# A change to a kernel

A Trainium2 kernel in raw Bass. Each change is traced through the code before it is run; then its result is given, and at the end why.

## The inputs

From the reference program:

~~~python
D_MODEL = 2048
BATCH = 1
SEQ = 512
DEPTH = 1
DEC_BATCH = 8
DEC_SEQ = 8
PAST_LEN = 2048
PAGE_SIZE = 128
A_WINDOWS = (128, 512, 2048)
A_DILATIONS = (1, 4, 16)
A_GROUPS = 3
A_HEADS = 8
A_HEAD_DIM = 128
A_WIDTH = A_HEADS * A_HEAD_DIM
A_QBLOCK = 128
ATT_SCALE = A_HEAD_DIM ** -0.5
SSM_D_INNER = D_MODEL
SSM_HEAD_DIM = 64
SSM_HEADS = SSM_D_INNER // SSM_HEAD_DIM
SSM_GROUPS = 8
SSM_D_STATE = 128
SSM_CONV_W = 4
SSM_CHUNK = 128
SSM_CONV_DIM = SSM_D_INNER + 2 * SSM_GROUPS * SSM_D_STATE
QKV_WIDTH = A_GROUPS * A_WIDTH
IN_SPLITS = (QKV_WIDTH, QKV_WIDTH, QKV_WIDTH, A_WIDTH, SSM_D_INNER, SSM_CONV_DIM, SSM_HEADS, D_MODEL, D_MODEL)
IN_WIDTH = sum(IN_SPLITS)
NORM_EPS = 1e-6
kernel_name = "hybrid_dilated_attn_ssd_step"
_drawn_inputs = setup_inputs
def setup_inputs(seed: int = 0) -> dict:
    key = jax.random.key(seed)
    ks = jax.random.split(key, 24)
    f32 = jnp.float32
    def nrm(k, shape, s):
        return jax.random.normal(k, shape, f32) * s
    wb = [min(w, PAST_LEN) for w in A_WINDOWS]
    kv_shape = lambda n: (DEPTH, DEC_BATCH, n, 2, A_HEADS, A_HEAD_DIM)
    dt0 = jnp.exp(jax.random.uniform(ks[15], (DEPTH, SSM_HEADS), f32, np.log(1e-3), np.log(1e-1)))
    return {
        "x_prompt": nrm(ks[0], (BATCH, SEQ, D_MODEL), 1.0),
        "x_sample": nrm(ks[1], (DEC_BATCH, DEC_SEQ, D_MODEL), 1.0),
        "cache_a_w128": nrm(ks[2], kv_shape(wb[0]), 1.0),
        "cache_a_w512": nrm(ks[3], kv_shape(wb[1]), 1.0),
        "cache_a_w2048": nrm(ks[4], kv_shape(wb[2]), 1.0),
        "state_conv": nrm(ks[5], (DEPTH, DEC_BATCH, SSM_CONV_W - 1, SSM_CONV_DIM), 1.0),
        "state_ssm": nrm(ks[6], (DEPTH, DEC_BATCH, SSM_HEADS, SSM_HEAD_DIM, SSM_D_STATE), 0.1),
        "c_prompt": nrm(ks[7], (BATCH, D_MODEL), 1.0),
        "c_sample": nrm(ks[8], (DEC_BATCH, D_MODEL), 1.0),
        "w_ada": nrm(ks[9], (DEPTH, D_MODEL, 3 * D_MODEL), 0.2 * D_MODEL ** -0.5),
        "b_ada": nrm(ks[10], (DEPTH, 3 * D_MODEL), 0.01),
        "g_pre": 1.0 + nrm(ks[11], (DEPTH, D_MODEL), 0.05),
        "g_post": 1.0 + nrm(ks[12], (DEPTH, D_MODEL), 0.05),
        "w_in": nrm(ks[13], (DEPTH, D_MODEL, IN_WIDTH), D_MODEL ** -0.5),
        "conv_w": nrm(ks[14], (DEPTH, SSM_CONV_W, SSM_CONV_DIM), SSM_CONV_W ** -0.5),
        "conv_b": nrm(ks[16], (DEPTH, SSM_CONV_DIM), 0.01),
        "dt_bias": dt0 + jnp.log(-jnp.expm1(-dt0)),
        "a_log": jnp.log(jax.random.uniform(ks[17], (DEPTH, SSM_HEADS), f32, 1.0, 16.0)),
        "d_skip": 1.0 + nrm(ks[18], (DEPTH, SSM_HEADS), 0.05),
        "g_ssm": 1.0 + nrm(ks[19], (DEPTH, SSM_D_INNER), 0.05),
        "w_o_a": nrm(ks[20], (DEPTH, A_WIDTH, D_MODEL), A_WIDTH ** -0.5),
        "w_o_b": nrm(ks[21], (DEPTH, SSM_D_INNER, D_MODEL), SSM_D_INNER ** -0.5),
        "w_o": nrm(ks[22], (DEPTH, D_MODEL, D_MODEL), D_MODEL ** -0.5),
    }
def setup_inputs(seed=0):
    import zlib
    import numpy as np
    out = dict(_drawn_inputs(seed))
    spreads = {}
    factors = {'g_post': 8.0, 'conv_b': 3.402, 'd_skip': 8.0, 'g_ssm': 8.0, 'w_o_a': 4.46}
    for name, (base, spread) in spreads.items():
        noise = np.random.default_rng([zlib.crc32(name.encode()), seed]).standard_normal(out[name].shape)
        drawn = base * np.exp(spread * noise) if base else spread * noise
        out[name] = __import__('jax').numpy.asarray(drawn.astype(out[name].dtype))
    for name, factor in factors.items():
        out[name] = (out[name] * factor).astype(out[name].dtype)
    return out
~~~

## The kernel

This version passes the check below. Parts that the changes do not touch are left out, as marked.

~~~python
from contextlib import ExitStack
import concourse.bass as bass
from concourse import mybir
F32 = mybir.dt.float32
F32R = mybir.dt.float32r
ACT = mybir.ActivationFunctionType
ALU = mybir.AluOpType
AX = mybir.AxisListType.X
ds = bass.ds
P = 128
D = 2048
KT = D // P
SEQ = 512
NB = 8
# ... lines 15 to 17 left out
NSEQ = 1 + NB
GROUPS = ((128, 1), (512, 4), (2048, 16))
H = 8
E = 128
AW = H * E
# ... lines 23 to 67 left out
class Mem:
# ... lines 69 to 75 left out
    def sem(self, name):
# ... lines 77 to 79 left out
        self.sems.append(self.nc.alloc_semaphore(name=name))
# ... lines 81 to 88 left out
UNITS = ([("q", g, h) for g in (2, 1, 0) for h in range(H)]
# ... lines 90 to 102 left out
NADA = 2 * KT
NGATE = KT
KA = AW // P
EARLY = (6, 12)
INSIDE = len(EARLY)
# ... lines 108 to 114 left out
SLOT_OF = {entry: NADA + i if i >= INSIDE else EARLY[i] for i, entry in enumerate(STREAM)}
ENTRY = {s: entry for entry, s in SLOT_OF.items()}
ENTRY.update({s: ("a", n) for n, s in enumerate(ADA_SLOT)})
SLOT, BEFORE, LOADS = [], [], []
# ... lines 119 to 185 left out
OG = 4
# ... lines 187 to 197 left out
def phase_all(nc, A, S):
    with ExitStack() as ctx:
# ... lines 200 to 202 left out
        raw = m.sb("w_raw", [P, 3, KT, P])
# ... lines 204 to 209 left out
        side = m.sb("side", [P, 18432])
        acc = [m.ps(f"acc{i}", (P, 2, 512)) for i in range(2)]
        ps_t, ps_w, ps_s = m.ps("ps_t"), m.ps("ps_w"), m.ps("ps_s", (P, 1024))
# ... lines 213 to 244 left out
        x = side[:, 0:5 * D].rearrange("p (t d) -> p t d", t=5)
        sq = side[:, 5 * D:6 * D]
        cact = side[0:NSEQ, 5 * D:6 * D]
        crow = side[0:NSEQ, 6 * D:7 * D]
        vrows = side[0:112, 14336:14464]
        cwrows = side[:, 14464:14592]
        mod = side[:, 14592:14880].rearrange("p (k s) -> p k s", s=2 * NSEQ)
        c32 = side[:, 14944:15456].rearrange("p (k s) -> p k s", s=32)
        part = side[:, 15456:15712].rearrange("p (a n) -> p a n", a=2)
        pick = side[:, 15712:15712 + NSEQ]
        hF = ev
        fourth = side[:, 15744:15744 + D].rearrange("p (k n) -> p k n", n=P)
        def ada_sums(n):
            col = 512 * (n % 2) + 256
            return ps_s[:, col:col + NSEQ]
        def slot(s):
# ... lines 261 to 266 stand in the diff
        og = side[:, 6144:8192].rearrange("p (a t e) -> p a t e", a=2, t=NT)
        qn = side[:, 2048:4096].rearrange("p (a t e) -> p a t e", a=2, t=NT)
        sc = side[:, 8192:9824].rearrange("p (t g r) -> p t g r", t=NT, g=3)
        sn = side[:, 8192:8288].rearrange("p (t g r) -> p t g r", t=NT, g=3)
        snf = side[:, 8192:8288].rearrange("p (t r) -> p t r", t=NT)
# ... lines 272 to 294 left out
        spare = raw[:, 2, :, :].rearrange("p k n -> p (k n)")
# ... lines 296 to 332 left out
        X, Y, Z = (ps_t, ps_w), ps_s[:, 0:512], ps_s[:, 512:1024]
        outs = [side[:, D * t:D * (t + 1)] for t in range(5)]
        gpost, gateP, gateS = (side[:, D * i:D * (i + 1)] for i in (5, 6, 7))
        xT = ([raw[:, i, :, :].rearrange("p k n -> p (k n)") for i in range(3)]
              + [side[:, 16384:18432], gpost])
        fstat = small[:, 0:15].rearrange("p (t a) -> p t a", a=3)
        fsum = vec[:, 0:5 * OG].rearrange("p (t a) -> p t a", a=OG)
        o_stage, junk = ev[:, 0, 0:512], ev[:, 1, 0:512]
        o_banks = [ps_t[:, :], ps_w[:, :], Y, Z] + [acc[(O0 - 1) % 2][:, i, :] for i in range(2)]
# ... lines 342 to 346 left out
        c_in, v_in, x_in, const_in = sems("c_in", "v_in", "x_in", "const_in")
        w_in, ra_in = sems("w_in0", "w_in1", "w_in2", "w_in3"), sems("ra_in0", "ra_in1", "ra_in2")
        c_act, c_t, v_t, set_up, pool_set = sems("c_act", "c_t", "v_t", "set_up", "pool_set")
        part_c, part_t = sems("part_c", "part_t")
        ada_used, sq_done, root_done, rstd_done, x_scaled = sems("ada_used", "sq_done", "root_done", "rstd_done", "x_scaled")
        mod_done, h_t, h_m, h_f, a_in, a_hi, a_lo = *sems("mod_done", "h_t", "h_m", "h_f"), sems("a_in0", "a_in1", "a_in2", "a_in3"), *sems("a_hi", "a_lo")
        gate_d, gate_out = sems("gate_d", "gate_out")
# ... lines 354 to 385 left out
        def after(eng, sem, n):
            if n > 0:
                eng.wait_ge(sem, n)
        def free_bank(eng, u):
# ... lines 390 to 393 left out
            elif KINDS[u] == "B":
# ... lines 395 to 398 left out
        def _(sp):
            def slot_free(s):
                kind, n = ENTRY[BEFORE[s]]
                if kind == "a":
                    sp.wait_ge(ada_used, n + 1)
# ... lines 404 to 411 left out
                else:
                    sp.wait_ge(ada_used, NADA + n + 1)
            def weights(u):
                s, kind = SLOT_OF["u", u], KINDS[u]
                slot_free(s)
                slot, n = raw[:, SLOT[s], :, :].rearrange("p k n -> p (k n)"), UNITS[u][2]
                if kind == "t":
                    sp.dma_start(raw[:, SLOT[s], :, 0:SH], A["w_dt_t"].rearrange("p (k n) -> p k n", n=SH)).then_inc(w_in[SLOT[s]], 16)
                elif kind == "A":
                    sp.dma_start(slot[:, 0:KA * P], A["w_o_a_t"][n]).then_inc(w_in[SLOT[s]], 16)
                    sp.dma_start(slot[:, KA * P:KA * P + TOK], S["projT"][COL_R + n * P:COL_R + (n + 1) * P, :]).then_inc(ra_in[SLOT[s]], 16)
                elif kind in "BO":
                    sp.dma_start(slot, A["w_o_b_t" if kind == "B" else "w_o_t"][n]).then_inc(w_in[SLOT[s]], 16)
                else:
                    n = unit_cols(u)[0]
                    n = n // P if n < COL_DT else (n - SH) // P
                    sp.dma_start(slot, A["w_in_t"][n]).then_inc(w_in[SLOT[s]], 16)
            sp.dma_start(crow[0:1, :], A["c_prompt"]).then_inc(c_in, 16)
            sp.dma_start(crow[1:NSEQ, :], A["c_sample"]).then_inc(c_in, 16)
# ... lines 431 to 437 left out
            for n in range(NADA):
                s = ADA_SLOT[n]
                for u in range(INSIDE):
                    if EARLY[u] == s - 1:
                        weights(u)
                if s >= PSLOTS:
                    slot_free(s)
                sp.dma_start(slot(s).rearrange("p k n -> p (k n)"), A["w_ada_t"][(n % 2) * KT + n // 2]).then_inc(w_in[SLOT[s]], 16)
            sp.dma_start(causal[:, :], A["causal"]).then_inc(const_in, 16)
# ... lines 447 to 453 stand in the diff
                                 S["rows"][0, :, gi].rearrange("p t e -> p (t e)")).then_inc(q_in[a], 16)
            def key_chunk(j):
                if j >= 2:
                    sp.wait_ge(d_mul, FIRST[j - 1])
# ... lines 458 to 468 left out
                if j >= 2:
                    sp.wait_ge(d_mul, NGR + FIRST[j - 1])
                s, c = DCHUNKS[j]
                sp.dma_start(kd[:, j % 2, :], A["vals_t"][s, c]).then_inc(d_in[j % 2], 16)
            def decode_loads(half):
                if half == KEYS0 - 3:
                    sp.wait_ge(smp_out, LAST_OUT[H - 1])
                    sp.wait_ge(h_t, KT)
                    sp.dma_start(maskd, A["mask_dec"].rearrange("p (t g r) -> p t g r", t=NT, g=3)).then_inc(const_in, 16)
                    query_rows(2, 0)
                if half == 38:
                    sp.wait_ge(smp_out, LAST_OUT[2 * H - 1])
                    query_rows(1, 1)
                for j in range(NCH):
                    if half == KEYS0 + grain_half(FIRST[j]) - 1:
                        key_chunk(j)
# ... lines 485 to 559 left out
            def state_rows(g):
                after(sp, ev_s, 16 * g)
# ... lines 562 to 564 left out
            def log_decays(g, i):
                _, t0, n = SORDER[i]
                after(sp, d4, 7 * g + (0, 0, 3, 4, 5)[i])
# ... lines 568 to 587 left out
            def ssm_loads(g, o):
# ... lines 589 to 593 left out
                if o == 3:
                    sp.wait_ge(sel_c, g + 1)
                    for dst, rows in ((A["p_conv"][0].rearrange("b k c -> (b k) c"), slice(0, 3)),
                                      (A["s_conv"][0].rearrange("b k c -> (b k) c"), slice(3, 27))):
# ... lines 598 to 626 left out
            def out_loads(half):
# ... lines 628 to 643 left out
                for n in range(KT):
                    if half == 2 * (B0 + n) - 1:
# ... lines 646 to 648 left out
                        after(sp, mr_d, 2 * (n - 2) + 1)
                        sp.dma_start(mix[:, n, :], S["maT"][n * P:(n + 1) * P, :]).then_inc(mr_in[n % 2], 16)
                        sp.dma_start(rbs[:, n % KA, :], S["projT"][COL_R + D + n * P:COL_R + D + (n + 1) * P, :]).then_inc(mr_in[n % 2], 16)
                if half == 2 * O0 + 4:
                    sp.wait_ge(a_lo, SPLIT_M + 2 * KT)
                    sp.wait_ge(gate_out, 16)
                    sp.dma_start(gpost, A["g_post"][0:1, :].to_broadcast((P, D))).then_inc(fin_in, 16)
                    sp.dma_start(gateP, S["gate"][0:1, :].to_broadcast((P, D))).then_inc(fin_in, 16)
                    for b in range(NB):
                        sp.dma_start(gateS[b * NT:(b + 1) * NT, :], S["gate"][b + 1:b + 2, :].to_broadcast((NT, D))).then_inc(fin_in, 16)
            def seen(u):
                lag = 8 if u < NGATE + 3 else 6 if u < A0 + 2 else 2 if u < A0 + 4 else 4
                return max(0, 2 * min(u, NGATE + 3) - 4, 2 * u - lag)
            for u in range(NU + 4):
                if INSIDE <= u < NU:
                    weights(u)
                if INSIDE <= u < INSIDE + NGATE:
                    gate_weights(u - INSIDE)
                if u == 1:
                    sp.wait_ge(h_t, KT)
                    sp.wait_ge(c_act, 1)
                    sp.dma_start(bgate, A["b_ada"][0:1, 2 * D:3 * D].to_broadcast((NSEQ, D))).then_inc(const_in, 16)
# ... lines 671 to 677 stand in the diff
                    dt_loads(half)
                    for g in range(SG):
                        if half == 2 * UNIT["x", g, 0]:
                            state_rows(g)
# ... lines 682 to 698 left out
            for part in range(2):
                cols = slice(part * D // 2, (part + 1) * D // 2)
                sp.wait_ge(f_d, 5 + part)
                sp.dma_start(A["y_prompt"][0, 3 * P:4 * P, cols], outs[3][:, cols]).then_inc(f_out, 16)
# ... lines 703 to 707 left out
        def _(pool):
# ... lines 709 to 716 left out
            def ssm(g, o):
                if o == 4:
                    pool.wait_ge(bt, 5 * g + 1)
                    after(pool, sn_t, 4 * g)
# ... lines 721 to 725 left out
                if o in (6, 12):
# ... lines 727 to 729 left out
                    for hh in range(2):
                        rows = slice(64 * hh, 64 * hh + 64)
# ... lines 732 to 735 left out
            def weights_low(u):
                cols = unit_cols(u)[1]
# ... lines 738 to 740 left out
                for part in range(2):
                    ks = slice(part * kt // 2, (part + 1) * kt // 2)
                    pool.wait_ge(hi, 2 * u + 1 + part)
                    dst = wh[:, u % 2, ks, SH:2 * SH] if KINDS[u] == "t" else wl[:, u % 2, ks, 0:cols]
                    nc.gpsimd.tensor_tensor(dst, raw[:, SLOT[s], ks, 0:cols],
                                            wh[:, u % 2, ks, 0:cols].bitcast(F32), ALU.subtract).then_inc(lo, 1)
# ... lines 747 to 763 left out
        def _(act_e):
# ... lines 765 to 778 left out
            nc.scalar.activation(root[:, 0:4], ssq[:, 0:4], ACT.Sqrt, bias=eps, scale=1.0 / D).then_inc(root_done, 1)
            nc.scalar.activation(root[0:SAMP, 4:5], ssq[0:SAMP, 4:5], ACT.Sqrt, bias=eps[0:SAMP, :], scale=1.0 / D).then_inc(root_done, 1)
# ... lines 781 to 783 left out
            def high(u):
                s, cols, kt = SLOT_OF["u", u], unit_cols(u)[1], depth(u)
                act_e.wait_ge(w_in[SLOT[s]], 16 * (LOADS[s]))
                if u >= 2:
                    act_e.wait_ge(used, u - 1)
                for part in range(2):
                    ks = slice(part * kt // 2, (part + 1) * kt // 2)
                    nc.scalar.activation(wh[:, u % 2, ks, 0:cols], raw[:, SLOT[s], ks, 0:cols], ACT.Copy).then_inc(hi, 1)
            def store_rows(u):
# ... lines 793 to 801 left out
                if kind == "v":
                    cols = slice(gi * AW + h * E, gi * AW + (h + 1) * E)
                    act_e.dma_start(S["kvtok"][:, cols].rearrange("(t p) e -> p t e", p=P), tokst[:, 0:4, :]).then_inc(tok_out, 16)
# ... lines 805 to 830 left out
            def store_unit(u):
# ... lines 832 to 850 left out
                nc.scalar.activation(ev[0:cols, c, :].rearrange("p (a n) -> p a n", a=2), banks, func).then_inc(evac, 1)
                if STORED[u]:
                    act_e.wait_ge(evac, EVACS[u])
                    t = SEQ if kind in "qk" else TOK
                    act_e.dma_start(S["projT"][col:col + cols, 0:t], ev[0:cols, c, 0:t]).then_inc(stored[c], 16)
# ... lines 856 to 859 left out
            def attention(half):
# ... lines 861 to 864 left out
                if at := step_of(half, 2):
# ... lines 866 to 869 left out
                    nc.scalar.activation(pT, ps_s[:, 0:768].rearrange("p (x q) -> p x q", x=6), ACT.Copy).then_inc(at_pc, 1)
# ... lines 871 to 980 left out
            def last_square(t):
                i, n = FIN.index(t), P if t < 4 else SAMP
                act_e.wait_ge(sq_done, 5 + 5 * (OG - 1) + i)
                act_e.wait_ge(o_c, 5 * (OG - 1) + i + 1)
                nc.scalar.activation(junk[0:n, :], o_bank(OG - 1, t), ACT.Square, accum_out=fsum[0:n, t, OG - 1:OG]).then_inc(sq_done, 1)
                act_e.wait_ge(f_sum, i + 2)
                nc.scalar.activation(fstat[0:n, t, 1:2], fstat[0:n, t, 0:1], ACT.Sqrt, bias=eps[0:n, :], scale=1.0 / D).then_inc(root_done, 1)
# ... lines 988 to 993 left out
            for u in range(NU):
# ... lines 995 to 1038 left out
                if 0 <= group < OG - 1:
# ... lines 1040 to 1044 left out
        def _(pe):
            pe.wait_ge(c_act, 1)
            for k in range(KT):
                mm = nc.tensor.transpose(ps_t[:, k * NSEQ:(k + 1) * NSEQ], cact[:, k * P:(k + 1) * P], ident[0:NSEQ, 0:NSEQ])
            mm.then_inc(c_t, 1)
            pe.wait_ge(set_up, 2)
            def vectors():
                pe.wait_ge(v_in, 80)
                nc.tensor.transpose(ps_w[:, 0:112], vrows, ident[0:112, 0:112])
                nc.tensor.transpose(ps_w[:, 128:256], cwrows, ident[:, :]).then_inc(v_t, 1)
            def partial_sums(src, n):
                for k in range(KT):
                    q = 32 * (k % 4)
                    mm = nc.tensor.matmul(ps_s[q:q + 32, (n % 2) * 512:(n % 2) * 512 + P], c32[:, k, :], slot(src)[:, k, :],
                                          start=(k < 4), stop=(k >= KT - 4))
                mm.then_inc(ada_used, 1)
            def both_halves(u, k):
                c, cols, last = u % 2, unit_cols(u)[1], depth(u) - 1
                if u < INSIDE and k == 0:
                    pe.wait_ge(lo, 2 * u + 2)
                pe.wait_ge(a_lo, FIRST_LOW.get(u, 0) + k + 1)
                for part in range(2):
                    out = acc[c][0:cols, part, 0:HALF]
                    high, low = operand(u, k, slice(part * HALF, (part + 1) * HALF))
                    nc.tensor.matmul(out, wh[:, c, k, 0:cols], high, start=(k == 0), stop=False)
                    nc.tensor.matmul(out, wh[:, c, k, 0:cols], low, start=False, stop=False)
                    mm = nc.tensor.matmul(out, wl[:, c, k, 0:cols], high, start=False, stop=(k == last))
                return mm
            def modulation(n):
                s = ADA_SLOT[n]
                pe.wait_ge(w_in[SLOT[s]], 16 * LOADS[s])
                if n >= 2:
                    pe.wait_ge(mod_done, n - 1)
                partial_sums(s, n)
            def feature_sums(n):
                pe.wait_ge(part_c, n + 1)
                if n == 0:
                    pe.wait_ge(set_up, 8)
                nc.tensor.matmul(ada_sums(n), part[:, n % 2, :], pick, start=True, stop=True).then_inc(part_t, 1)
            def columns(k):
# ... lines 1085 to 1088 left out
                for t in range(5):
                    n = P if t < 4 else SAMP
                    out = ps_t[:, t * P:t * P + n] if t < 4 else ps_w[:, 0:n]
# ... lines 1092 to 1109 left out
                both_halves(1, k - LAG)
                mm = both_halves(0, k)
            mm.then_inc(used, 1)
            for k in range(KT - LAG, KT):
                mm = both_halves(1, k)
# ... lines 1115 to 1131 stand in the diff
                if half == 0:
                    pe.wait_ge(lo, 2 * u + 2)
                for k in range(KT):
                    high, low = operand(u, k, slice(half * HALF, (half + 1) * HALF))
                    nc.tensor.matmul(out, wh[:, c, k, 0:2 * SH], high, start=(k == 0), stop=False)
                    mm = nc.tensor.matmul(out, wh[:, c, k, 0:2 * SH], low, start=False, stop=(k == KT - 1))
                return mm
            def multiply(u, half):
                c, cols, kt = u % 2, unit_cols(u)[1], depth(u)
# ... lines 1141 to 1157 left out
                out = acc[c][0:cols, half, 0:HALF]
# ... lines 1159 to 1163 left out
                for k in range(kt):
                    if half == 0 and 2 * k == kt:
                        pe.wait_ge(lo, 2 * u + 2)
                    high, low = operand(u, k, slice(half * HALF, (half + 1) * HALF))
                    nc.tensor.matmul(out, wh[:, c, k, 0:cols], high, start=(k == 0), stop=False)
                    nc.tensor.matmul(out, wh[:, c, k, 0:cols], low, start=False, stop=False)
                    mm = nc.tensor.matmul(out, wl[:, c, k, 0:cols], high, start=False, stop=(k == kt - 1))
# ... lines 1171 to 1188 left out
            def attention(half):
                if at := step_of(half, 6):
                    n = 4 * at[0] + at[1]
                    pe.wait_ge(at_on, n + 1)
                    nc.tensor.transpose(ps_w[:, 2 * P:3 * P], oN, ident[:, :]).then_inc(at_ot, 1)
                if at := step_of(half, 0):
# ... lines 1195 to 1200 left out
                    nc.tensor.matmul(ps_s[:, 0:512], qk[:, 0, r:SEQ:4], qk[:, 3, :], start=True, stop=True)
                    nc.tensor.matmul(ps_s[:, 512:640], qk[:, 1, r:SEQ:4], qk[:, 4, r:SEQ:4], start=True, stop=True)
                    nc.tensor.matmul(ps_s[:, 640:768], qk[:, 2, r:SEQ:4], qk[:, 5, r:SEQ:4], start=True,
                                     stop=True).then_inc(at_sc, 1)
                if at := step_of(half, 2):
                    n = 4 * at[0] + at[1]
                    pe.wait_ge(at_e, n + 1)
                    for y in range(6):
                        mm = nc.tensor.transpose(ps_s[:, y * P:(y + 1) * P], prow[:, y * P:(y + 1) * P], ident[:, :])
                    mm.then_inc(at_pt, 1)
                if at := step_of(half, 4):
# ... lines 1212 to 1221 left out
                    nc.tensor.matmul(ps_w[:, P:2 * P], pT[:, 5, :], vP[:, 8 + r, :], start=False, stop=True).then_inc(at_o, 1)
# ... lines 1223 to 1339 left out
            def last_b():
                u = O0 - 1
                c = u % 2
                for k in LAST_B:
                    for part in range(2):
                        out = acc[c][:, part, 0:HALF]
                        high, low = operand(u, k, slice(part * HALF, (part + 1) * HALF))
# ... lines 1347 to 1355 left out
            def out_steps(u, half):
                g, quad = (u - O0) // 4, (u - O0) % 4
                pe.wait_ge(lo, 2 * u + 1 + half)
                for kk in (2 * half, 2 * half + 1):
                    k = 4 * quad + kk
# ... lines 1361 to 1374 left out
                    for t in range(4):
                        out, tok = o_bank(g, t), slice(t * P, (t + 1) * P)
# ... lines 1377 to 1388 left out
            def last_tile(u, t):
                g, quad = OG - 1, (u - O0) % 4
                for kk in range(4):
                    k = 4 * quad + kk
# ... lines 1393 to 1398 left out
                    else:
                        out, tok = o_bank(g, t), slice(t * P, (t + 1) * P)
# ... lines 1401 to 1405 left out
                elif quad == 3:
                    mm.then_inc(o_t, 1)
            def last_pair():
                for u, t in LAST_PAIR:
                    last_tile(u, t)
                    if u == NU - 1 and t == 0:
                        fold_samples(OG - 1)
            for u in range(NU):
                if u == NU - 2:
                    last_pair()
                if u >= NU - 2:
                    continue
                if u >= INSIDE:
                    multiply(u, 0)
# ... lines 1420 to 1427 stand in the diff
                    multiply(u, 1)
                if u and u - 1 in LAST_ROWS:
                    sample_rows(u - 1)
                attention(2 * u + 1)
                for g, o in ssm_steps(2 * u + 1):
                    ssm(g, o)
                if INSIDE <= u < INSIDE + NGATE:
                    gate(u - INSIDE)
# ... lines 1436 to 1441 left out
        def _(dve):
# ... lines 1443 to 1447 left out
            nc.vector.tensor_copy(c32[:, :, 0:NSEQ], ps_t[:, 0:KT * NSEQ].rearrange("p (k s) -> p k s", s=NSEQ)).then_inc(set_up, 1)
            TT(pick, ident[:, 0:NSEQ], ident[:, 32:32 + NSEQ], ALU.add).then_inc(set_up, 1)
            for q in (2, 3):
                dve.wait_ge(set_up, q + 1)
                TT(pick, pick, ident[:, 32 * q:32 * q + NSEQ], ALU.add).then_inc(set_up, 1)
            TT(fold[:, :], ident[:, 0:SAMP], ident[:, SAMP:P], ALU.add).then_inc(set_up, 1)
            dve.wait_ge(v_t, 1)
            TC(vec[:, 0:112], ps_w[:, 0:112]).then_inc(set_up, 1)
            TC(vec[:, 112:240], ps_w[:, 128:256]).then_inc(set_up, 1)
            dve.wait_ge(set_up, 8)
            TS(b1, vec[:, KT:2 * KT], 1.0, None, ALU.add).then_inc(set_up, 1)
            dve.wait_ge(set_up, 9)
            def partials(n):
                dve.wait_ge(ada_used, n + 1)
                if n >= 2:
                    dve.wait_ge(part_t, n - 1)
                nc.vector.tensor_copy(part[:, n % 2, :], ps_s[:, (n % 2) * 512:(n % 2) * 512 + P]).then_inc(part_c, 1)
            def modulate(n):
                k = n // 2
                dve.wait_ge(part_t, n + 1)
                src = ada_sums(n)
                if n % 2 == 0:
                    TS(mod[:, k, 0:NSEQ], src, vec[:, k:k + 1], None, ALU.add).then_inc(mod_done, 1)
                else:
                    TS(mod[:, k, NSEQ:2 * NSEQ], src, b1[:, k:k + 1], vec[:, 48 + k:49 + k], ALU.add, ALU.mult).then_inc(mod_done, 1)
# ... lines 1473 to 1475 left out
            def normed(k):
# ... lines 1477 to 1479 left out
                psm = ps_w[:, 0:SAMP].rearrange("p (b t) -> p b t", t=NT)
                TT(hs, psm, mod[:, k, NSEQ + 1:2 * NSEQ].unsqueeze(2).broadcast_to((P, NB, NT)), ALU.mult).then_inc(h_m, 1)
                TS(hF[:, k % 2, 0:SEQ], ps_t[:, :], mod[:, k, NSEQ:NSEQ + 1], mod[:, k, 0:1], ALU.mult, ALU.add)
                dve.wait_ge(h_m, k + 1)
                TT(hs, hs, mod[:, k, 1:NSEQ].unsqueeze(2).broadcast_to((P, NB, NT)), ALU.add).then_inc(h_f, 1)
# ... lines 1485 to 1493 left out
            for k in range(KT):
# ... lines 1495 to 1498 left out
                partials(2 * k + 1)
                for j in NORM_ORDER[k]:
                    normed(j)
                modulate(2 * k + 1)
# ... lines 1503 to 1518 stand in the diff
                gi = SETS[s][0]
                if first:
                    dve.wait_ge(d_in[j % 2], 16 * (j // 2 + 1))
                if n == 0:
# ... lines 1523 to 1532 left out
                TR(sc[:, t, gi, 16 * c:16 * c + 16], prod.rearrange("p (r e) -> p r e", e=E), AX, ALU.add).then_inc(d_sum, 1)
            def key_news(gi, a, x0):
                for x in range(2):
                    n, t = x0 + x, slice(4 * x, 4 * x + 4)
# ... lines 1537 to 1542 left out
                    TR(sn[:, t, gi, :], prod.rearrange("p (t r e) -> p t r e", t=4, r=4), AX, ALU.add).then_inc(n_sum, 1)
            def value_grain(n):
# ... lines 1545 to 1557 left out
                TR(og[:, 0 if gi == 2 else 1, t, 32 * c:32 * c + 32], prod.rearrange("p (e r) -> p e r", r=64), AX,
                   ALU.add).then_inc(d_sum, 1)
            def merge(n):
                TT(og[:, 0, :, :], og[:, 0, :, :], og[:, 1, :, :], ALU.add).then_inc(o_add, 1)
                dve.wait_ge(o_add, n)
            def value_news(t):
# ... lines 1564 to 1566 left out
                if t < NT:
# ... lines 1568 to 1572 left out
                    TR(og[:, 1, t, :], prod[:, 0:1536].rearrange("p (e n) -> p e n", n=12), AX, ALU.add).then_inc(n_sum, 1)
# ... lines 1574 to 1578 left out
            def softmax(half):
                if half == SOFT0:
                    dve.wait_ge(d_sum, NGR)
                    dve.wait_ge(const_in, 64)
                    TT(sc[:, :, :, 0:8], sc[:, :, :, 0:8], maskd[:, :, :, 0:8], ALU.add).then_inc(sm_m, 1)
# ... lines 1584 to 1599 left out
                if half == NEWS0 + 4:
# ... lines 1601 to 1604 left out
                    TT(sn, sn, maskd[:, :, :, 8:12], ALU.add).then_inc(sm_m, 1)
# ... lines 1606 to 1608 left out
                if half == NEWS0 + 7:
# ... lines 1610 to 1614 left out
                    TT(fin[:, 11, :], fin[:, 0, :], fin[:, 4, :], ALU.add).then_inc(sm_m, 1)
# ... lines 1616 to 1620 left out
                if half == NEWS0 + 10:
# ... lines 1622 to 1624 left out
                    TT(fin[:, 10, :], fin[:, 2, :], fin[:, 6, :], ALU.add).then_inc(sm_m, 1)
                    dve.wait_ge(sm_m, 13)
                    TT(fin[:, 11, :], fin[:, 11, :], fin[:, 10, :], ALU.add).then_inc(sm_m, 1)
# ... lines 1628 to 1634 left out
            def attention(half):
                if at := step_of(half, 0):
# ... lines 1637 to 1644 left out
                    TT(prow[:, 0:SEQ], ps_s[:, 0:SEQ], mprompt[:, 3 - r:3 - r + SEQ], ALU.add).then_inc(at_m, 1)
                    TT(prow[:, SEQ:768], ps_s[:, SEQ:768], mprompt[:, MASK0:MASK0 + 2 * P], ALU.add).then_inc(at_m, 1)
# ... lines 1647 to 1655 left out
                if at := step_of(half, 4):
# ... lines 1657 to 1659 left out
                    TS(oN, ps_w[:, P:2 * P], stat[:, 3:4], None, ALU.mult).then_inc(at_on, 1)
                if at := step_of(half, 6):
# ... lines 1662 to 1665 left out
                    TT(za[:, r:SEQ:4], ps_w[:, 2 * P:3 * P], za[:, r:SEQ:4], ALU.mult).then_inc(at_g, 1)
# ... lines 1667 to 1672 left out
            def dt_part(half):
                u = UNIT["t", 0, 0]
                if half == 2 * BLOCK0 + 5:
# ... lines 1676 to 1678 left out
                    STT(dr, dt_raw, hv[:, 0:1], dt_rest, ALU.add, ALU.add).then_inc(dt_d, 1)
                    dve.wait_ge(dt_d, 1)
                    STT(dn, dr, -1.0, dr, ALU.mult, ALU.min).then_inc(dt_d, 1)
                if half == 2 * BLOCK0 + 7:
                    dve.wait_ge(dt_a, 3)
                    STT(dtv, dr, 0.0, dn, ALU.max, ALU.add).then_inc(dt_d, 1)
# ... lines 1685 to 1687 left out
                    nc.vector.tensor_tensor_scan(csv, seg, dn, 0.0, ALU.mult, ALU.add).then_inc(dt_d, 1)
# ... lines 1689 to 1693 left out
            def conv(g, q):
# ... lines 1695 to 1712 left out
                TS(xp, ev[:, c, 0:SEQ], w[3], bias, ALU.mult, ALU.add).then_inc(cv, 1)
                dve.wait_ge(ev_s, 4 * n + 2)
                TS(xs, es[:, :, 3:11], w[3], bias, ALU.mult, ALU.add).then_inc(cv, 1)
                for lag in (1, 2, 3):
                    dve.wait_ge(cv, 8 * n + 2 * lag)
                    STT(xp[:, lag:], ev[:, c, 0:SEQ - lag], w[3 - lag], xp[:, lag:], ALU.mult, ALU.add).then_inc(cv, 1)
                    STT(xs, es[:, :, 3 - lag:11 - lag], w[3 - lag], xs, ALU.mult, ALU.add).then_inc(cv, 1)
            def decays(g, i):
# ... lines 1721 to 1729 left out
                else:
# ... lines 1731 to 1733 left out
                    TR(de4[0:SAMP, :], lastm, AX, ALU.add).then_inc(d4, 1)
# ... lines 1735 to 1758 left out
            def finished(g, i):
# ... lines 1760 to 1764 left out
                for j in range(2):
                    STT(yT[:, j, t0:t0 + n], xa[:, j, t0:t0 + n], dsk[:, 2 * g + j:2 * g + j + 1], Y[:, j * P:j * P + n],
                        ALU.mult, ALU.add).then_inc(yd, 1)
# ... lines 1768 to 1773 left out
                if i >= 2:
# ... lines 1775 to 1779 left out
                    TT(St, St, Z[:, 0:256], ALU.add).then_inc(sd, 1)
            def states_add(g, k):
# ... lines 1782 to 1784 left out
                TT(hv4, hv4, Z, ALU.add).then_inc(sn_a, 1)
            def ssm(g, o):
# ... lines 1787 to 1810 left out
                if o == 16:
                    dve.wait_ge(yz, 6 * g + 4)
                    dve.wait_ge(yd, 10 * g + 2)
                    TT(yT[:, :, SEQ:TOK], yT[:, :, SEQ:TOK], yo, ALU.add).then_inc(yz, 1)
# ... lines 1815 to 1819 left out
                if o == 18:
                    dve.wait_ge(ysq_d, g + 1)
                    TT(ysq[:, 0, :], ysq[:, 0, :], ysq[:, 1, :], ALU.add).then_inc(ysum, 1)
# ... lines 1823 to 1827 left out
            def gate_a(n):
# ... lines 1829 to 1832 left out
                dve.wait_ge(ra_in[SLOT[s]], 16 * sum(1 for v in range(A0, u + 1) if SLOT[SLOT_OF["u", v]] == SLOT[s]))
# ... lines 1834 to 1837 left out
            def gate_b(n):
# ... lines 1839 to 1849 left out
                TT(mix[:, n, :], mix[:, n, :], ev[:, c, :], ALU.add).then_inc(mr_d, 1)
# ... lines 1851 to 1862 left out
            outP = side[:, 0:4 * D].rearrange("p (t d) -> p t d", t=4)
            def gated_out(g):
                cols = slice(512 * g, 512 * g + 512)
                dve.wait_ge(gg_d, 2)
                for t in range(4):
# ... lines 1868 to 1871 left out
                    TT(outP[:, t, cols], o_bank(g, t), gateP[:, cols], ALU.mult).then_inc(o_c, 1)
                dve.wait_ge(o_f, g + 1)
                TT(outs[4][0:SAMP, cols], o_bank(g, 4), gateS[0:SAMP, cols], ALU.mult).then_inc(o_c, 1)
            def gated_last(t):
                g, cols = OG - 1, slice(512 * (OG - 1), 512 * OG)
                if t == 4:
                    dve.wait_ge(o_f, g + 1)
                    TT(outs[4][0:SAMP, cols], o_bank(g, 4), gateS[0:SAMP, cols], ALU.mult).then_inc(o_c, 1)
# ... lines 1880 to 1884 left out
                TT(outP[:, t, cols], o_bank(g, t), gateP[:, cols], ALU.mult).then_inc(o_c, 1)
            def mean_square(t):
                n = P if t < 4 else SAMP
                dve.wait_ge(sq_done, 5 + 5 * (OG - 1) + FIN.index(t) + 1)
                TR(fstat[0:n, t, 0:1], fsum[0:n, t, :], AX, ALU.add).then_inc(f_sum, 1)
# ... lines 1890 to 1893 left out
            def residual(t):
                i = FIN.index(t)
                dve.wait_ge(rstd_done, 3 + i)
                dve.wait_ge(o_c, 5 * (OG - 1) + i + 1)
                if t < 3:
                    dve.wait_ge(xt_in[t], 16)
                    STT(outs[t], outs[t], fstat[:, t, 2:3], xT[t], ALU.mult, ALU.add).then_inc(f_d, 1)
                    return
                dve.wait_ge(c_in, 80)
                if t == 4:
                    STT(outs[4][0:SAMP, :], outs[4][0:SAMP, :], fstat[0:SAMP, 4, 2:3], xT[4][0:SAMP, :], ALU.mult, ALU.add).then_inc(f_d, 1)
                    return
                for piece in range(2):
                    cols = slice(piece * D // 2, (piece + 1) * D // 2)
                    STT(outs[3][:, cols], outs[3][:, cols], fstat[:, 3, 2:3], xT[3][:, cols], ALU.mult, ALU.add).then_inc(f_d, 1)
# ... lines 1909 to 1911 left out
            for half in range(2 * NU):
                u = half // 2
                if half % 2 == 0 and u:
                    if KINDS[u - 1] == "A":
                        gate_a(u - 1 - A0)
                    if KINDS[u - 1] == "B":
                        gate_b(u - 1 - B0)
# ... lines 1919 to 1928 stand in the diff
                for n in grains.get(half - VALS0, ()):
                    value_grain(n)
                if NEWV0 <= half <= NEWV0 + NT:
                    value_news(half - NEWV0)
                attention(half)
# ... lines 1934 to 1991 left out
OUTS = (("y_prompt", (1, SEQ, D)), ("y_sample", (NB, NT, D)),
# ... lines 1993 to 1996 left out
def build(nc, A):
    S = {"gate": nc.dram_tensor("gate", (NSEQ, D), F32).ap(),
         "projT": nc.dram_tensor("projT", (INW, TOK), F32).ap(),
         "csT": nc.dram_tensor("csT", (SH, TOK), F32).ap(),
         "ynT": nc.dram_tensor("ynT", (D, TOK), F32).ap(),
         "maT": nc.dram_tensor("maT", (D, TOK), F32).ap(),
# ... lines 2003 to 2005 left out
    phase_all(nc, A, S)
def layouts(inputs):
    import numpy as np
    def tiles(w):
# ... lines 2010 to 2016 stand in the diff
    keys = np.empty((NSETS, 4, P, 16 * E), np.float32)
    vals = np.empty((NSETS, 4, P, 32 * 64), np.float32)
    for s, (gi, cls, _) in enumerate(SETS):
        d = GROUPS[gi][1]
        rows = caches[gi][:, cls:cls + (P - 1) * d + 1:d]
        keys[s] = rows[:, :, 0].reshape(NB, 2, 4, 16, H, E).transpose(2, 1, 0, 4, 3, 5).reshape(4, P, 16 * E)
        vals[s] = rows[:, :, 1].reshape(NB, 2, 64, H, 4, 32).transpose(4, 1, 0, 3, 5, 2).reshape(4, P, 32 * 64)
    out["keys_t"], out["vals_t"] = keys, vals
    out["d_skip_t"] = np.ascontiguousarray(np.repeat(inputs["d_skip"][0].reshape(KT, 2).T, P // 2, axis=0))
    for name in ("w_o_a", "w_o_b"):
        out[name + "_t"] = tiles(inputs[name][0])
    out["w_o_t"] = np.ascontiguousarray(inputs["w_o"][0].reshape(4, 4, P, OG, 512).transpose(3, 0, 2, 1, 4)).reshape(KT, P, 4 * 512)
    order = [[conv_tile(g, q) for q in range(4)] for g in range(SG)]
    rows = inputs["state_conv"][0].reshape(NB, CW - 1, CONV // P, P)[:, :, order]
    out["state_conv_t"] = np.ascontiguousarray(rows.transpose(2, 4, 3, 0, 1)).reshape(SG, P, 4 * NB * (CW - 1))
    states = inputs["state_ssm"][0].reshape(2, 4, SG, 2, 2, 64, P)
    out["state_t"] = np.ascontiguousarray(states.transpose(2, 3, 0, 6, 1, 4, 5)).reshape(SG, 4, P, 4 * P)
    return out
def kernel(**inputs):
    import numpy as np
# ... lines 2037 to 2039 left out
    arrays, A = {}, {}
    for name in NAMES:
        arrays[f"in_{name}"] = np.ascontiguousarray(inputs[name])
    for name, a in layouts(inputs).items():
# ... lines 2044 to 2049 left out
        A[name] = nc.dram_tensor(f"out_{name}", shape, F32, kind="ExternalOutput").ap()
# ... lines 2051 to 2053 left out
~~~

## The check

Each version is built for the chip and then run in the instruction-level simulator with its race detector on. The run must end, and the outputs must be finite and agree with the reference within bounds. A version can fail by a data race, a semaphore race, a deadlock, NaN or inf, wrong values, a read of memory that it has not written, or a refusal by the build. The simulator fills memory that was never written with NaN and refuses most reads of bytes that still belong to an earlier tile.

## Change 1, to the kernel above

~~~diff
--- before.py
+++ after.py
@@ -261,6 +261,7 @@
             return fourth if SLOT[s] == 3 else raw[:, SLOT[s], :, :]
         bgate = side[0:NSEQ, 10208:10208 + D]
         grow = side[0:NSEQ, 10208 + D:10208 + 2 * D]
+        wide = side[:, 15744:16256]
         kd = side[:, 0:4096].rearrange("p (a n) -> p a n", a=2)
         prod = side[:, 4096:6144]
         qd = side[:, 6144:8192].rearrange("p (a t e) -> p a t e", a=2, t=NT)
@@ -447,7 +448,7 @@
             def gate_weights(n):
                 s = SLOT_OF["g", n]
                 slot_free(s)
-                sp.dma_start(raw[:, SLOT[s], :, :].rearrange("p k n -> p (k n)"), A["w_ada_t"][2 * KT + n]).then_inc(w_in[SLOT[s]], 16)
+                sp.dma_start(raw[:, SLOT[s], :, :].rearrange("p k n -> p (k n)"), A["w_gate_t"][n]).then_inc(w_in[SLOT[s]], 16)
             def query_rows(gi, a):
                 for half in range(2):
                     sp.dma_start(qd[half * 64:half * 64 + 64, a, :, :].rearrange("p t e -> p (t e)"),
@@ -671,7 +672,7 @@
                     sp.dma_start(mprompt, A["mask_prompt"]).then_inc(const_in, 16)
                 for half in range(seen(u), seen(u + 1)):
                     if half == 2 * (NGATE + INSIDE) + 4:
-                        sp.wait_ge(gate_d, NGATE)
+                        sp.wait_ge(gate_d, OG)
                         sp.dma_start(S["gate"], grow).then_inc(gate_out, 16)
                     decode_loads(half)
                     attention_loads(half)
@@ -1115,17 +1116,21 @@
             mm.then_inc(used, 1)
             def gate(n):
                 s = SLOT_OF["g", n]
+                g, quad = n // 4, n % 4
+                w = slot(s).rearrange("p (a k) n -> p a (k n)", a=4)
                 pe.wait_ge(w_in[SLOT[s]], 16 * (LOADS[s]))
-                if n >= 2:
-                    pe.wait_ge(part_c, NADA + n - 1)
-                else:
+                if n == 0:
                     pe.wait_ge(mod_done, NADA)
-                partial_sums(s, n)
-            def gate_rows(n):
-                pe.wait_ge(part_c, NADA + n + 1)
-                if n:
-                    pe.wait_ge(gate_d, n)
-                nc.tensor.matmul(ps_w[0:NSEQ, 0:P], pick, part[:, n % 2, :], start=True, stop=True).then_inc(part_t, 1)
+                elif quad == 0 and g >= 2:
+                    pe.wait_ge(part_c, NADA + g - 1)
+                for a in range(4):
+                    mm = nc.tensor.matmul(ps_s[32 * a:32 * a + 32, (g % 2) * 512:(g % 2) * 512 + 512], c32[:, 4 * quad + a, :], w[:, a, :],
+                                          start=(quad == 0), stop=(quad == 3))
+                mm.then_inc(ada_used, 1)
+            def gate_rows(g):
+                pe.wait_ge(part_c, NADA + g + 1)
+                after(pe, gate_d, g)
+                nc.tensor.matmul(ps_w[0:NSEQ, :], pick, wide, start=True, stop=True).then_inc(part_t, 1)
             def both_limbs(u, half):
                 c = u % 2
                 out = acc[c][0:2 * SH, half, 0:HALF]
@@ -1420,8 +1425,8 @@
                 if u and u - 1 in HEAD_ROWS:
                     token_rows(u - 1)
                 attention(2 * u)
-                if INSIDE < u <= INSIDE + NGATE:
-                    gate_rows(u - INSIDE - 1)
+                if INSIDE < u <= INSIDE + NGATE and (u - INSIDE) % 4 == 0:
+                    gate_rows((u - INSIDE) // 4 - 1)
                 for g, o in ssm_steps(2 * u):
                     ssm(g, o)
                 if u >= INSIDE:
@@ -1503,16 +1508,17 @@
                 if 0 <= 2 * k + 1 - SCALED < 5:
                     scale_x(2 * k + 1 - SCALED)
             normed(KT - 1)
-            def gate_partials(n):
-                dve.wait_ge(ada_used, NADA + n + 1)
-                if n >= 2:
-                    dve.wait_ge(part_t, NADA + n - 1)
-                nc.vector.tensor_copy(part[:, n % 2, :], ps_s[:, (n % 2) * 512:(n % 2) * 512 + P]).then_inc(part_c, 1)
-            def gate(n):
-                dve.wait_ge(part_t, NADA + n + 1)
-                if n == 0:
+            def gate_partials(g):
+                dve.wait_ge(ada_used, NADA + 4 * g + 4)
+                if g:
+                    dve.wait_ge(part_t, NADA + g)
+                nc.vector.tensor_copy(wide, ps_s[:, (g % 2) * 512:(g % 2) * 512 + 512]).then_inc(part_c, 1)
+            def gate(g):
+                cols = slice(512 * g, 512 * g + 512)
+                dve.wait_ge(part_t, NADA + g + 1)
+                if g == 0:
                     dve.wait_ge(const_in, 48)
-                TT(grow[:, n * P:(n + 1) * P], ps_w[0:NSEQ, 0:P], bgate[:, n * P:(n + 1) * P], ALU.add).then_inc(gate_d, 1)
+                TT(grow[:, cols], ps_w[0:NSEQ, :], bgate[:, cols], ALU.add).then_inc(gate_d, 1)
             def key_grain(n):
                 j, t = GRAINS[n]
                 (s, c), first = DCHUNKS[j], FIRST[j] == n
@@ -1919,10 +1925,10 @@
                 if u == A0 and half % 2 == 0:
                     for k in range(KA):
                         low_oa(k)
-                if half % 2 and INSIDE <= u < INSIDE + NGATE:
-                    gate_partials(u - INSIDE)
-                if half % 2 == 0 and INSIDE < u <= INSIDE + NGATE:
-                    gate(u - INSIDE - 1)
+                if half % 2 and INSIDE <= u < INSIDE + NGATE and (u - INSIDE) % 4 == 3:
+                    gate_partials((u - INSIDE) // 4)
+                if half % 2 == 0 and INSIDE < u <= INSIDE + NGATE and (u - INSIDE) % 4 == 0:
+                    gate((u - INSIDE) // 4 - 1)
                 for n in grains.get(half - KEYS0, ()):
                     key_grain(n)
                 softmax(half)
@@ -2010,7 +2016,9 @@
         k, n = w.shape
         return np.ascontiguousarray(w.reshape(k // P, P, n // P, P).transpose(2, 1, 0, 3)).reshape(n // P, P, (k // P) * P)
     w = inputs["w_in"][0]
-    out = {"w_ada_t": tiles(inputs["w_ada"][0]),
+    ada = inputs["w_ada"][0]
+    out = {"w_ada_t": tiles(ada[:, :2 * D]),
+           "w_gate_t": np.ascontiguousarray(ada[:, 2 * D:].reshape(4, 4, P, OG, 512).transpose(3, 0, 2, 1, 4)).reshape(NGATE, P, 4 * 512),
            "w_in_t": tiles(np.concatenate([w[:, :COL_DT], w[:, COL_R:]], axis=1)),
            "w_dt_t": np.ascontiguousarray(w[:, COL_DT:COL_R].reshape(KT, P, SH).transpose(1, 0, 2)).reshape(P, KT * SH)}
     caches = [inputs["cache_a_w128"][0], inputs["cache_a_w512"][0], inputs["cache_a_w2048"][0]]
~~~

### Trace

1. The hunks, in order.
 - `wide = side[:, 15744:16256]`: new 512-column F32 view, inside the columns of `fourth`.
 - `gate_weights`: source becomes `A["w_gate_t"][n]`; destination and `w_in` unchanged.
 - SP: wait on `gate_d` before storing `grow` goes from NGATE (16) to OG (4).
 - PE `gate`/`gate_rows`: 512-column products in the `ps_s` banks, accumulated over four units; one fold of `wide` into `ps_w[0:NSEQ, :]` per group. Semaphores `ada_used`, `part_c`, `part_t`, `gate_d`.
 - PE loop: `gate_rows` every fourth unit.
 - DVE `gate_partials`/`gate`: per group, 512 wide; the DVE loop follows.
 - Host: `w_ada_t` holds the first 2·D columns; new `w_gate_t`.

2. Host layout. `ada[:, 2*D:]` is 2048 x 2048. `reshape(4, 4, P, OG, 512)` makes the row index (4·i + a)·128 + p and the column g·512 + c. `transpose(3, 0, 2, 1, 4)` gives [g, i, p, a, c], reshaped to 16 tiles of P x 2048. Tile n = 4g + i matches `g, quad = n // 4, n % 4`. On chip, `w` is "p (a k) n -> p a (k n)" with a=4, so a spans 4·128 = 512 elements, and `w[:, a, :]` is the host's [p, a, 0:512]. The stationary operand `c32[:, 4 * quad + a, :]` is feature block 4·quad + a, the same rows. For n=0: blocks 0 to 3, columns 0:512. For n=6: g=1, quad=2, blocks 8 to 11, columns 512:1024. For n=15: blocks 12 to 15, columns 1536:2048. All agree.

3. Does `w_ada_t` still serve its reader? The load uses `(n % 2) * KT + n // 2` for n in 0..31, at most 16 + 15 = 31. `tiles` of 4096 columns gives 32 tiles. The layout dictionary is walked by `layouts(inputs).items()`, so the new name enters like the others; the loop's body is left out.

4. Accumulation flags. Each quad writes four outputs at partitions 32a:32a+32 of bank g % 2, with `start=(quad == 0)`. Could the second start clear the first's bits? The Trainium skill's PSUM page puts the zero region at one 2 KiB bank times the quadrants written, and the four outputs lie in four different quadrants, so each clears only its own. An output of 512 fp32 is exactly one bank. Quads 1 to 3 follow without start, and quad 3 stops. Matmuls complete in program order, so the `ada_used` increment on a=3 covers all four.

5. Accumulation now stays open over four units. Does another printed instruction write `ps_s` in units 2 to 17? The modulation products precede it, because `pe.wait_ge(mod_done, NADA)` is at n=0. Prompt attention writes `ps_s` but needs k and v projections, whereas `UNITS` opens with 24 q units, beyond unit 17. `token_rows` and `sample_rows` are left out. The earlier version also used both banks in every pair of these units with no wait on such a user, which makes another user there unlikely, though it does not rule one out.

6. Bank reuse. g=0 and g=1 start after `mod_done` reached 32: DVE's modulations have read bank 0 and bank 1, and its partial copies come before `part_t` and so before those. g=2 at n=8 waits for `part_c` ≥ NADA + 1, which the copy of g=0 posts. g=3 at n=12 waits for NADA + 2, the copy of g=1. Only quad 0 waits, but later quads are behind it on the same queue. DVE's copy of g=0 from bank 0 is complete before PE fills bank 1, since `gate_rows(0)` waits for it ahead of n=4: no collision. The removed wait for n=1 is covered by n=0's.

7. `wide` hand-over. DVE `gate_partials(0)` waits for `ada_used` ≥ 36, which is n=3 complete, then writes `wide` and makes `part_c` 33. PE `gate_rows(0)` waits for `NADA + 0 + 1` = 33. `gate_partials(1)` waits for `part_t` ≥ NADA + 1, which `gate_rows(0)` posts on reading `wide`. For g=3: `ada_used` 48, `part_t` 35, `part_c` 36. One buffer, with a wait in each direction.

8. Whose bytes were at 15744:16256? `fourth` (15744:17792) held modulation weights in slot 3. `partial_sums` read it, and `ada_used` ≥ 36 is past all 32 of those. Its loads landed before PE read them. `weights` and `gate_weights` address `raw[:, SLOT[s]]`, whose second axis is 3, so they cannot put a tile in `fourth`. `pick` ends at 15721. `xT[3]` starts at 16384. The question that remains is `mprompt`: `const_in` ≥ 48 counts causal, bgate and mprompt, so it is in flight or landed during the gate units, and its view lies in lines left out. The printed lines show no overlap, but neither do they exclude one.

9. `ps_w`. `gate_rows(g)` waits `after(pe, gate_d, g)`, so DVE has read group g−1 from the whole row before it is overwritten. `normed(KT-1)` read `ps_w` earlier on DVE, before the copy whose `part_c` PE awaits; that copy itself follows the `ada_used` wait. The widened columns 128:512 share the bank with the former 0:128. Prompt attention's columns 128:384 come after unit 24. DVE `gate(g)` waits for `part_t` ≥ NADA + g + 1, then adds one PSUM operand and one SBUF operand: allowed. `bgate` and `grow` are 2048 columns each; g=3 ends at 2048.

10. Loop conditions. DVE partials at odd halves of u = 5, 9, 13, 17 (`(u - INSIDE) % 4 == 3`), g = 0..3. PE rows at u = 6, 10, 14, 18, `(u - INSIDE) // 4 - 1` = 0..3; DVE `gate` at the same even halves. PE issues `gate(n)` at the end of unit u = n + 2, so n=3 closes at u=5, before the DVE copy needs it, and PE needs that copy only at u=6 after `multiply(6, 0)`. DVE then waits for rows within the same unit. No cycle appears.

11. Counts elsewhere. `slot_free` waits for `ada_used` ≥ NADA + n + 1; each gate product still posts one, so weights flow as before. SP at half 40 waits for `gate_d` ≥ 4; DVE posts the fourth at half 36. `seen(23)` = 40, so SP reaches half 40 with unit 23's weights already issued, and unit 18 is not held up. That wait also puts later SP loads behind the last read of `wide`. Could a hidden wait still ask for old `part_c`, `part_t` or `gate_d` totals? No printed one does.

12. Operand legality: F32 lhsT of 32 columns with a 512-wide moving operand is within the 128 x 512 limit; attention already makes a 512-column product into `ps_s`. `pick` [P, 9] by `wide` [P, 512] gives [9, 512] in one bank. `pick` sums rows 32q + s over q, which folds the four a parts.

13. Weighing: layout, flags, waits and totals all close. The riskiest new access is DVE's write of `wide` over `fourth`, closed against its readers by `dve.wait_ge(ada_used, NADA + 4 * g + 4)`; what remains open is an unseen tenant of those columns or an unseen wait on an old total. The forecast is that the version passes.

Verdict before the run: it passes the check (chance of passing: 80 in 100).

### Result

The version failed with a semaphore race.

~~~text
SemaphoreRace: SP (I-167) increments semaphore 103:const_in from 48 to 64 and is not ordered after DVE (I-29038)'s wait for it >= 48, which can be met by SP (I-127) (incremented it to 32), SP (I-128) (incremented it to 48) and also by SP (I-128) (incremented it to 48) and this update: on hardware the wait may pass after either.
~~~

## Trying a fix

DVE's wait for `const_in` >= 48 in `gate(0)` is meant to count causal, bgate and mprompt. I-128 is the increment to 48, evidently mprompt's. I-167, from 48 to 64, is the maskd load in `decode_loads`. DMA completions are unordered, so I-167 must follow that wait. SP waits there only for `smp_out` and `h_t`. Before the change, `gate(0)` ran at half 6 and PE's `gate_rows(1)` waited for `gate_d` >= 1 at unit 4, which likely carried the order through the sample rows to `smp_out`. Now `gate(0)` runs at half 12, and PE first waits for `gate_d` at unit 10, after the rows of unit 7. The maskd load needs the order directly: `gate_d` >= 1 is posted behind DVE's wait. Moving DVE's wait earlier would rest on left-out lines.

~~~diff
--- before.py
+++ after.py
@@ -476,4 +476,5 @@
                     sp.wait_ge(smp_out, LAST_OUT[H - 1])
                     sp.wait_ge(h_t, KT)
+                    sp.wait_ge(gate_d, 1)
                     sp.dma_start(maskd, A["mask_dec"].rearrange("p (t g r) -> p t g r", t=NT, g=3)).then_inc(const_in, 16)
                     query_rows(2, 0)
~~~

The first `gate_d` increment comes from the addition after DVE's `const_in` wait, so I-167 is ordered behind it. A deadlock is unlikely: the `smp_out` wait likely already needs PE at unit 8, past `gate_rows(0)`, and DVE needs none of the later key loads before half 12. The remaining risk is another order that the handshake in every unit used to supply, or a hidden tenant of `wide`. Chance of passing: 80 in 100.

The patched version passed the check.

The run confirms that the added wait removes the reported race and that no second fault was behind it in this check; the patched version was not run on a chip. It cures the fault and keeps the whole change. The `maskd` load did not have to follow DVE's wait, as the try says: ordering it after the three increments that the wait counts would also have been safe. It gives up starting `maskd` and the SP loads behind it before `gate(0)` has finished. That DVE needs none of the later key loads before half 12 rested on left-out lines, such as the value of `KEYS0`.

## Why change 1 failed

An increment that a wait does not count is safe when it is ordered after that wait or after the increments counted; this is a settled rule of the check. The former `gate_d` handshake from unit 4 on had likely put the `maskd` load behind DVE's wait, but the path from there through the sample rows to `smp_out` lies in left-out lines, so that part is inferred. The Trainium skill's DMA page gives the same hazard: concurrent DMAs on one semaphore can fill a count before an earlier one lands. Many units separate these loads, so actual chip damage is unclear.

The trace in hindsight. Step 8 came closest. It says "`const_in` ≥ 48 counts causal, bgate and mprompt" and uses that to ask about memory overlap. It did not ask whether a fourth load could contribute, although `decode_loads` prints the `maskd` load with `.then_inc(const_in, 16)`, and `softmax` waits for 64.

Step 10 recorded `gate_rows` at u = 6, 10, 14, 18 but did not compare u=10 with u=4, where the old `gate_d` ≥ 1 wait stood. Step 11, "Counts elsewhere", checked totals of `ada_used` and `gate_d` and possible hidden waits, but not whether the delayed wait still preceded the next increment of its semaphore. The two waits printed just before the `maskd` load are the place to ask that; the patched version adds the missing third.

Step 13's "layout, flags, waits and totals all close" was false for the waits. Its open items, an unseen tenant and an unseen total, were not the fault, and the patched version passes without touching either.

To carry over. When a change delays a consumer's wait on a semaphore shared by several loads, or makes handshakes rarer, list every later increment of that semaphore. Then check that a remaining wait chain still holds each one back until either the consumer's wait has passed or the increments that it counts have landed.
